# A change to a kernel

A Trainium2 kernel in Tile. Each change is traced through the code before it is run; then its result is given, and at the end why.

## The inputs

From the reference program:

~~~python
D_MODEL = 1024
BATCH = 1
SEQ = 1024
DEPTH = 1
D_MIX = D_MODEL
GDN_HEADS = 4
GDN_DK = 128
GDN_DV = 128
MLSTM_HEADS = 4
MLSTM_DK = 128
MLSTM_DV = 128
N_DIR = 2
CONV_K = 5
CHUNK = 64
PEER_HEADS = 8
PEER_NKEYS = 128
PEER_N = PEER_NKEYS * PEER_NKEYS
PEER_DKEY = 256
PEER_TOPK = 16
PEER_BLOCK = 128
EPS = 1e-6
GDN_QK = GDN_HEADS * GDN_DK
GDN_V = GDN_HEADS * GDN_DV
ML_QK = MLSTM_HEADS * MLSTM_DK
ML_V = MLSTM_HEADS * MLSTM_DV
SPLIT_SIZES = (GDN_QK, GDN_QK, GDN_V, GDN_V, N_DIR * GDN_HEADS, N_DIR * GDN_HEADS,
               ML_QK, ML_QK, ML_V, ML_V, N_DIR * MLSTM_HEADS, N_DIR * MLSTM_HEADS)
D_IN = sum(SPLIT_SIZES)
kernel_name = "hybrid_gdn_mlstm_peer_block"
_drawn_inputs = setup_inputs
def setup_inputs(seed: int = 0) -> dict:
    key = jax.random.key(seed)
    ks = jax.random.split(key, 20)
    f32 = jnp.float32
    nrm = lambda k, shp, sc: jax.random.normal(k, shp, f32) * sc
    dt = jnp.exp(jax.random.uniform(ks[5], (DEPTH, N_DIR, GDN_HEADS), f32,
                                    np.log(1e-3).astype(np.float32), np.log(1e-1).astype(np.float32)))
    return {
        "x": nrm(ks[0], (BATCH, SEQ, D_MODEL), 1.0),
        "norm1_g": 1.0 + nrm(ks[1], (DEPTH, D_MODEL), 0.02),
        "w_in": nrm(ks[2], (DEPTH, D_MODEL, D_IN), D_MODEL ** -0.5),
        "conv_w": nrm(ks[3], (DEPTH, 2 * GDN_QK + GDN_V, CONV_K), CONV_K ** -0.5),
        "gdn_a_log": jnp.log(jax.random.uniform(ks[4], (DEPTH, N_DIR, GDN_HEADS), f32, 1.0, 16.0)),
        "gdn_dt_bias": jnp.log(jnp.expm1(dt)),
        "gdn_norm_g": 1.0 + nrm(ks[6], (DEPTH, GDN_DV), 0.02),
        "mlstm_i_bias": nrm(ks[7], (DEPTH, N_DIR, MLSTM_HEADS), 0.1),
        "mlstm_f_bias": jax.random.uniform(ks[8], (DEPTH, N_DIR, MLSTM_HEADS), f32, 3.0, 6.0),
        "mlstm_norm_g": 1.0 + nrm(ks[9], (DEPTH, ML_V), 0.02),
        "w_out": nrm(ks[10], (DEPTH, D_MIX, D_MODEL), D_MIX ** -0.5),
        "norm2_g": 1.0 + nrm(ks[11], (DEPTH, D_MODEL), 0.02),
        "peer_wq": nrm(ks[12], (DEPTH, D_MODEL, PEER_HEADS * PEER_DKEY), D_MODEL ** -0.5),
        "peer_keys": nrm(ks[13], (DEPTH, PEER_HEADS, 2, PEER_NKEYS, PEER_DKEY // 2), (PEER_DKEY // 2) ** -0.5),
        "peer_u": nrm(ks[14], (DEPTH, PEER_N, D_MODEL), D_MODEL ** -0.5),
        "peer_v": nrm(ks[15], (DEPTH, PEER_N, D_MODEL), PEER_HEADS ** -0.5),
        "normf_g": 1.0 + nrm(ks[16], (D_MODEL,), 0.02),
    }
def setup_inputs(seed=0):
    import zlib
    import numpy as np
    out = dict(_drawn_inputs(seed))
    spreads = {}
    factors = {'gdn_norm_g': 35.623,
     'mlstm_i_bias': 7.752,
     'mlstm_norm_g': 41.871,
     'normf_g': 23.404,
     'norm2_g': 16.866}
    for name, (base, spread) in spreads.items():
        noise = np.random.default_rng([zlib.crc32(name.encode()), seed]).standard_normal(out[name].shape)
        drawn = base * np.exp(spread * noise) if base else spread * noise
        out[name] = __import__('jax').numpy.asarray(drawn.astype(out[name].dtype))
    for name, factor in factors.items():
        out[name] = (out[name] * factor).astype(out[name].dtype)
    return out
~~~

## The kernel

This version passes the check below. Parts that the changes do not touch are left out, as marked.

~~~python
import math
from contextlib import ExitStack
import concourse.bass as bass
import concourse.tile as tile
from concourse import mybir
from concourse._compat import with_exitstack
F32 = mybir.dt.float32
F32R = mybir.dt.float32r
I32 = mybir.dt.int32
U32 = mybir.dt.uint32
AF = mybir.ActivationFunctionType
OP = mybir.AluOpType
PSUM = bass.MemoryType.PSUM
P = 128
S = 1024
D = 1024
KD = D // P
NT = S // P
# ... lines 19 to 24 stand in the diff
NK = 128
PH = 8
HK = PH * TOPK
CAND = [(a, min(TOPK, TOPK // (a + 1))) for a in range(8)]
NCAND = sum(c for _, c in CAND) + 8
C_GQ, C_GK, C_GV, C_GZ, C_GA, C_GB, C_MQ, C_MK, C_MV, C_MO, C_MI, C_MF = (
    0, 512, 1024, 1536, 2048, 2056, 2064, 2576, 3088, 3600, 4112, 4120)
@with_exitstack
def kernel_body(ctx, tc, x, norm1_g, w_in, conv_w, gdn_a_log, gdn_dt_bias, gdn_norm_g,
                             mlstm_i_bias, mlstm_f_bias, mlstm_norm_g, w_out, norm2_g, peer_wq,
                             peer_keys, peer_u, peer_v, normf_g, out, dbg=None):
    nc = tc.nc
    V, A, G, T = nc.vector, nc.scalar, nc.gpsimd, nc.tensor
    dma = nc.sync.dma_start
    def scratch(name, shape, dt=F32):
        return nc.dram_tensor(name, shape, dt, kind="Internal").ap()
    def pool(stack, name, bufs=1, space=None):
        kw = {} if space is None else {"space": space}
        return stack.enter_context(tc.tile_pool(name=name, bufs=bufs, **kw))
    x2d = x.rearrange("b s d -> (b s) d")
    out2d = out.rearrange("b s d -> (b s) d")
    w_in2 = w_in.rearrange("l d c -> (l d) c")
    w_out2 = w_out.rearrange("l d c -> (l d) c")
    wq2 = peer_wq.rearrange("l d c -> (l d) c")
    keys = peer_keys.rearrange("l h p k d -> (l h p) k d")
    u_tab = peer_u.rearrange("l e d -> (l e) d")
# ... lines 51 to 59 stand in the diff
    with ExitStack() as st:
        tp = pool(st, "tmpc")
        pi = tp.tile([P, P], I32, name="pi")
        G.iota(pi, pattern=[[0, P]], base=0, channel_multiplier=1)
        ji = tp.tile([P, P], I32, name="ji")
        G.iota(ji, pattern=[[1, P]], base=0, channel_multiplier=0)
        dl = []
        for l in range(8):
            a = tp.tile([P, P], I32, name=f"a{l}")
            b = tp.tile([P, P], I32, name=f"b{l}")
            V.tensor_scalar(a, pi, l, None, op0=OP.logical_shift_right)
            V.tensor_scalar(b, ji, l, None, op0=OP.logical_shift_right)
            d_ = tp.tile([P, P], F32, name=f"d{l}")
            V.tensor_tensor(d_, a, b, op=OP.subtract)
            dl.append(d_)
        V.tensor_scalar(ident, dl[0], 0.0, None, op0=OP.is_equal)
        V.tensor_scalar(negm[:, 0], dl[0], 0.0, -BIG, op0=OP.is_gt, op1=OP.mult)
        V.tensor_scalar(negm[:, 1], dl[0], 0.0, -BIG, op0=OP.is_lt, op1=OP.mult)
        for l in range(7):
            same = tp.tile([P, P], F32, name=f"same{l}")
            V.tensor_scalar(same, dl[l + 1], 0.0, None, op0=OP.is_equal)
            for d, v in ((0, 1.0), (1, -1.0)):
                V.scalar_tensor_tensor(lvl[:, d, l], dl[l], v, same, op0=OP.is_equal, op1=OP.mult)
    def colvec(name, ap1d, n):
        t = cst.tile([P, n], F32, name=name)
# ... lines 85 to 96 stand in the diff
    gsc = scratch("gsc", [12, P, S])
    gat = scratch("gat", [4 * 8, S])
# ... lines 99 to 105 stand in the diff
        dma(raw, src[:, c0:c0 + n].rearrange("(k p) c -> p k c", p=P))
        hi = pl.tile([P, KD, n], F32R, name=f"{name}hi", bufs=bufs)
        lo = pl.tile([P, KD, n], F32R, name=f"{name}lo", bufs=bufs)
        A.copy(hi, raw)
        G.tensor_tensor(lo, raw, hi.bitcast(F32), op=OP.subtract)
        return hi, lo
    def mm3(ps, lh, ll, rh, rl, nk):
        k = 0
        for i in range(nk):
            for a, b in ((lh, rh), (lh, rl), (ll, rh)):
                T.matmul(ps, a(i), b(i), start=(k == 0), stop=(k == 3 * nk - 1))
                k += 1
    def rstd(pl, ssq, n, width, name):
        r = pl.tile([P, n], F32, name=name)
# ... lines 120 to 128 stand in the diff
                A.copy(dsth[:, 4 * q:4 * q + 4], ps)
                V.tensor_tensor(dstl[:, 4 * q:4 * q + 4], ps, dsth[:, 4 * q:4 * q + 4].bitcast(F32), op=OP.subtract)
            else:
                for j in range(4):
                    k = 4 * q + j
                    A.activation(dsth[:, k], ps[:, j], AF.Copy, scale=gcol[:, k:k + 1])
                    V.scalar_tensor_tensor(dstl[:, k], ps[:, j], gcol[:, k:k + 1], dsth[:, k].bitcast(F32),
                                           op0=OP.mult, op1=OP.subtract)
    st_m = ExitStack()
    mp = pool(st_m, "mp")
    mqT = mp.tile([P, NH, S], F32, name="mqT")
# ... lines 140 to 147 stand in the diff
    pr = pool(st_p, "pr")
    pp = pool(st_p, "pp", bufs=2, space=PSUM)
    hTh = pr.tile([P, KD, S], F32R, name="hTh")
    hTl = pr.tile([P, KD, S], F32R, name="hTl")
    st_f = ExitStack()
    fr = pool(st_f, "fr")
    for t in range(NT):
        xt = fr.tile([P, D], F32, name="xt", bufs=2)
        dma(xt, x2d[t * P:(t + 1) * P])
        sq = fr.tile([P, D], F32, name="sqj", bufs=1)
        ssq = fr.tile([P, 1], F32, name="ssq", bufs=2)
        A.activation(sq, xt, AF.Square, accum_out=ssq)
        r = fr.tile([P, 1], F32, name="r1", bufs=2)
        A.activation(r, ssq, AF.Sqrt, bias=epsc, scale=1.0 / D)
        V.reciprocal(r, r)
        V.tensor_scalar(xt, xt, r, None, op0=OP.mult)
        split_T(pp, xt, hTh[:, :, t * P:(t + 1) * P], hTl[:, :, t * P:(t + 1) * P], g1)
    def proj_T(wh, wl, w0, half):
        ps = pp.tile([P, 512], F32, name="psP", tag="pp")
        sl = slice(half * 512, half * 512 + 512)
        mm3(ps, lambda k: wh[:, k, w0:w0 + P], lambda k: wl[:, k, w0:w0 + P],
            lambda k: hTh[:, k, sl], lambda k: hTl[:, k, sl], KD)
        return ps, sl
    def proj_R(wh, wl, t):
        n = wh.shape[2]
        ps = pp.tile([P, 512], F32, name="psP", tag="pp")
        sl = slice(t * P, t * P + P)
        mm3(ps[:, :n], lambda k: hTh[:, k, sl], lambda k: hTl[:, k, sl],
            lambda k: wh[:, k], lambda k: wl[:, k], KD)
        return ps[:, :n]
    graw = fr.tile([P, KD, 32], F32, name="graw")
    dma(graw[:, :, 0:16], w_in2[:, C_GA:C_GA + 16].rearrange("(k p) c -> p k c", p=P))
    dma(graw[:, :, 16:32], w_in2[:, C_MI:C_MI + 16].rearrange("(k p) c -> p k c", p=P))
# ... lines 181 to 187 left out
    for half in range(2):
        ps, sl = proj_T(gwh, gwl, 0, half)
# ... lines 190 to 199 left out
    for j, b in enumerate((gdn_dt_bias, gdn_a_log, mlstm_i_bias, mlstm_f_bias)):
        src = bass.AP(tensor=b.tensor, offset=b.offset, ap=[[1, 8], [0, NT], [1, 1]])
# ... lines 202 to 217 left out
        A.activation(a, a, AF.Exp, scale=-1.0)
        A.activation(a, a, AF.Ln, bias=1.0)
        V.scalar_tensor_tensor(dst, src, 0.0, a, op0=OP.max, op1=OP.add)
# ... lines 221 to 234 left out
    A.activation(c_kd, Gc, AF.Exp, bias=Gl, scale=-1.0)
# ... lines 236 to 257 left out
    V.tensor_tensor(mwl, Bl, cal, op=OP.add)
# ... lines 259 to 262 left out
    for d in range(2):
        for j in range(2):
            dma(rec[32 * d:32 * d + 4, j],
                cols[j:j + 1, 32 * d:32 * d + 32].rearrange("o (h n) -> (o h) n", n=NT))
    V.tensor_tensor_scan(rec[0:4, 2], rec[0:4, 0], rec[0:4, 1], 0.0, OP.add, OP.max)
    V.tensor_tensor_scan(rec[32:36, 2, ::-1], rec[32:36, 0, ::-1], rec[32:36, 1, ::-1], 0.0, OP.add, OP.max)
    V.tensor_copy(rec[0:4, 3, 1:], rec[0:4, 2, :NT - 1])
    V.tensor_copy(rec[32:36, 3, :NT - 1], rec[32:36, 2, 1:])
    for d in range(2):
        dma(cols[2:3, 32 * d:32 * d + 32].rearrange("o (h n) -> (o h) n", n=NT), rec[32 * d:32 * d + 4, 3])
    mst = gtile("mst", 1)
    dma(mst, cols[2:3].rearrange("o u -> u o"))
    Mc = gtile("Mc")
    V.tensor_scalar(Mc, ca, mst, None, op0=OP.max)
# ... lines 277 to 280 left out
    A.activation(c_si, Mc, AF.Exp, bias=mst, scale=-1.0)
    c_em = gtile("c_em")
    V.tensor_tensor(c_em, Bc, Mc, op=OP.add)
    A.activation(c_em, c_em, AF.Exp, scale=-1.0)
    c_ws = gtile("c_ws")
    A.activation(c_ws, c_a, AF.Exp, bias=nMl)
    sold = last(c_si, "sold")
    dma(cols[3:4].rearrange("o u -> u o"), gte)
    dma(cols[4:5].rearrange("o u -> u o"), sold)
    for j in range(2):
        dma(gall[:, j], bass.AP(tensor=cols.tensor, offset=cols.offset + (3 + j) * NU, ap=[[0, P], [1, NU]]))
    for j, r in enumerate((Gc, c_be, Mc)):
        dma(rowb[j].rearrange("d h n c -> (d h n) c"), r)
    J_NG, J_KD, J_BE, J_EG, J_NBE, J_A, J_SI, J_EM = range(8)
    tcols = (c_nG, c_kd, c_be, c_eG, c_nbe, c_a, c_si, c_em)
    for q in range(2):
        ps = pp.tile([P, 4, NU], F32, name="psC", tag="pp")
# ... lines 298 to 304 stand in the diff
    def rows_bcast(pl, j, d, n, name):
        t = pl.tile([P, NH, P], F32, name=name)
        src = bass.AP(tensor=rowb.tensor, offset=rowb.offset + ((j * 2 + d) * NH * NT + n) * P,
                      ap=[[0, P], [NT * P, NH], [1, P]])
        dma(t, src)
        return t
    def units(d, n):
        return slice(d * 32 + n, d * 32 + 32, NT)
    def unit(d, h, n):
        return d * 32 + h * NT + n
    ksc = HD ** -0.5
    for dst, c0, sc in ((mqT, C_MQ, None), (mkT, C_MK, ksc)):
        for h in range(NH):
            wh, wl = split_w(wp, w_in2, c0 + h * P, P)
            for half in range(2):
                ps, sl = proj_T(wh, wl, 0, half)
                if sc is None:
                    A.copy(dst[:, h, sl], ps)
                else:
                    A.mul(dst[:, h, sl], ps, sc)
    st_w.close()
    st_w = ExitStack()
    wp = pool(st_w, "wp2")
    WC = 256
    for cc in range(512 // WC):
        wh, wl = split_w(wp, w_in2, C_MV + cc * WC, WC)
        for t in range(NT):
            ps = proj_R(wh, wl, t)
            A.copy(vaug[:, t, 2 * cc:2 * cc + 2, :HD], ps.rearrange("p (h e) -> p h e", e=HD))
    st_w.close()
    Cst = [None, None]
    for step in range(NT):
        for d in range(2):
# ... lines 338 to 374 left out
            pk = psM.tile([P, NH, P], F32, name="psQ")
# ... lines 376 to 385 left out
            else:
                for h in range(NH):
                    u = unit(d, h, n)
                    V.scalar_tensor_tensor(Cn[:, h], Cst[d][:, h], gall[:, 1, u:u + 1], pc[:, h, :HD + 1],
                                           op0=OP.mult, op1=OP.add)
            Cst[d] = Cn
    st_w = ExitStack()
    wp = pool(st_w, "wp3")
    for ct in range(12):
        wh, wl = split_w(wp, w_in2, C_GQ + ct * P, P)
        xp = wp.tile([P, S + 4], F32, name="xp", bufs=2)
        V.memset(xp[:, 0:2], 0.0)
        V.memset(xp[:, S + 2:], 0.0)
        for half in range(2):
            ps, sl = proj_T(wh, wl, 0, half)
            A.copy(xp[:, 2 + half * 512:2 + half * 512 + 512], ps)
        cv = wp.tile([P, S], F32, name="cv", bufs=2)
        V.tensor_scalar(cv, xp[:, 0:S], cw[:, ct, 0:1], None, op0=OP.mult)
        for j in range(1, 5):
            V.scalar_tensor_tensor(cv, xp[:, j:j + S], cw[:, ct, j:j + 1], cv, op0=OP.mult, op1=OP.add)
        A.activation(cv, cv, AF.Silu)
        dma(gsc[ct], cv)
    st_w.close()
    st_w = ExitStack()
    wp = pool(st_w, "wp4")
    for dst, c0, fn in ((zsc, C_GZ, AF.Silu), (osc, C_MO, AF.Sigmoid)):
        for cc in range(512 // WC):
            wh, wl = split_w(wp, w_in2, c0 + cc * WC, WC)
            for t in range(NT):
                ps = proj_R(wh, wl, t)
                zt = wp.tile([P, WC], F32, name="zt", bufs=1)
                A.activation(zt, ps, fn)
                dma(dst[t, :, cc * WC:cc * WC + WC], zt)
# ... lines 419 to 425 stand in the diff
    qT = gq.tile([P, NH, S], F32, name="qT")
    kT = gq.tile([P, NH, S], F32, name="kT")
    krow = gq.tile([P, NT, NH, HD], F32, name="krow")
    vrow = gq.tile([P, NT, NH, HD], F32, name="vrow")
    gw = pool(st_g, "gw", bufs=2)
    psI = pool(st_g, "psI", bufs=4, space=PSUM)
    psS = pool(st_g, "psS", bufs=4, space=PSUM)
    for ty in range(3):
        for h in range(NH):
            src = gw.tile([P, S], F32, name="gsrc")
            dma(src, gsc[ty * NH + h])
            for q in range(2):
                ps = psI.tile([P, 4, P], F32, name="psI")
                for j in range(4):
                    T.transpose(ps[:, j], src[:, (4 * q + j) * P:(4 * q + j + 1) * P], ident)
                if ty == 2:
                    A.copy(vrow[:, 4 * q:4 * q + 4, h], ps)
                    continue
                sq = gw.tile([P, 4, P], F32, name="sq")
                A.activation(sq, ps, AF.Square)
                ss = gw.tile([P, 4], F32, name="ss")
                V.tensor_reduce(ss, sq, axis=mybir.AxisListType.X, op=OP.add)
                A.activation(ss, ss, AF.Sqrt, bias=epsc)
                V.reciprocal(ss, ss)
# ... lines 450 to 454 left out
                V.tensor_tensor(rows, ps, ss[:, :, None].to_broadcast([P, 4, P]), op=OP.mult)
                pb = psS.tile([P, 4, P], F32, name="psS")
                for j in range(4):
                    T.transpose(pb[:, j], rows[:, j], ident)
# ... lines 459 to 461 left out
    for step in range(NT):
        for d in range(2):
# ... lines 464 to 491 left out
            for l in range(1, 7):
# ... lines 493 to 495 left out
                X = gw.tile([P, NH, P], F32, name="X")
                A.copy(X, px)
                pa = psI.tile([P, NH, P], F32, name="psI")
# ... lines 499 to 523 left out
            first = step < NT // 2
            if step:
                pqs = psS.tile([P, NH, P], F32, name="psS")
                for h in range(NH):
                    T.matmul(pqs[:, h], qT[:, h, cs], Sst[d][:, h], start=True, stop=True)
                for h in range(NH):
                    u = unit(d, h, n)
                    if first:
                        A.mul(o_acc[:, n, h], pqs[:, h], gcol[:, J_EG, u:u + 1])
                    else:
                        V.scalar_tensor_tensor(o_acc[:, n, h], pqs[:, h], gcol[:, J_EG, u:u + 1],
                                               o_acc[:, n, h], op0=OP.mult, op1=OP.add)
            po = psS.tile([P, NH, P], F32, name="psS")
            for h in range(NH):
                T.matmul(po[:, h], qkT[:, h], vn[:, h], start=True, stop=True)
            if step:
                V.tensor_tensor(o_acc[:, n], po, o_acc[:, n], op=OP.add)
            else:
                V.tensor_copy(o_acc[:, n], po)
            if step == NT - 1:
                continue
            kd = gw.tile([P, NH, P], F32, name="kd")
            G.tensor_tensor(kd, krow[:, n], cbc(J_KD), op=OP.mult)
            pu = psS.tile([P, NH, P], F32, name="psS")
            for h in range(NH):
                T.matmul(pu[:, h], kd[:, h], vn[:, h], start=True, stop=True)
            Sn = gw.tile([P, NH, P], F32, name=f"S{d}")
            if step == 0:
                A.copy(Sn, pu)
            else:
                for h in range(NH):
                    u = unit(d, h, n)
                    V.scalar_tensor_tensor(Sn[:, h], Sst[d][:, h], gall[:, 0, u:u + 1], pu[:, h],
# ... lines 557 to 563 stand in the diff
        pp = pool(st, "pp2", bufs=4, space=PSUM)
        g2b = wo.tile([P, D], F32, name="g2b")
        dma(g2b, bass.AP(tensor=norm2_g.tensor, offset=norm2_g.offset, ap=[[0, P], [1, D]]))
        wohl = []
        for c in range(2):
            wohl.append(split_w(wo, w_out2, c * 512, 512, "wo"))
        for t in range(NT):
            y = wo.tile([P, 2, NH, HD], F32, name="y", bufs=2)
            for i, (src, gsrc) in enumerate(((o_acc, zsc), (h_acc, osc))):
                gt = wo.tile([P, 512], F32, name="gt", bufs=2)
                dma(gt, gsrc[t])
                sq = wo.tile([P, NH, HD], F32, name="sq", bufs=1)
                A.activation(sq, src[:, t], AF.Square)
                ss = wo.tile([P, NH], F32, name="ss", bufs=2)
                V.tensor_reduce(ss, sq, axis=mybir.AxisListType.X, op=OP.add)
                A.activation(ss, ss, AF.Sqrt, bias=epsc, scale=1.0 / HD)
                V.reciprocal(ss, ss)
                V.tensor_tensor(y[:, i], src[:, t], ss[:, :, None].to_broadcast([P, NH, HD]), op=OP.mult)
                V.tensor_tensor(y[:, i], y[:, i], gt.rearrange("p (h e) -> p h e", e=HD), op=OP.mult)
            yh = wo.tile([P, KD, P], F32R, name="yh", bufs=2)
            yl = wo.tile([P, KD, P], F32R, name="yl", bufs=2)
            split_T(pp, y.rearrange("p a h e -> p (a h e)"), yh, yl, gy)
            xt = wo.tile([P, D], F32, name="xt", bufs=2)
            dma(xt, x2d[t * P:(t + 1) * P])
            for c in range(2):
                ps = pp.tile([P, 512], F32, name="psO", tag="pp")
                mm3(ps, lambda k: yh[:, k], lambda k: yl[:, k],
                    lambda k: wohl[c][0][:, k], lambda k: wohl[c][1][:, k], KD)
                V.tensor_tensor(xt[:, c * 512:c * 512 + 512], ps, xt[:, c * 512:c * 512 + 512], op=OP.add)
            dma(x2sc[t * P:(t + 1) * P], xt)
            sq = wo.tile([P, D], F32, name="sq2", bufs=1)
            ssq = wo.tile([P, 1], F32, name="ssq", bufs=2)
            A.activation(sq, xt, AF.Square, accum_out=ssq)
            A.activation(ssq, ssq, AF.Sqrt, bias=epsc, scale=1.0 / D)
            V.reciprocal(ssq, ssq)
# ... lines 599 to 736 stand in the diff
_OUTS = [((1, S, D), 'float32')]
def kernel(**inputs):
    import numpy as _np
    import concourse.bacc as _bacc
    import concourse.tile as _tile
    from concourse.bass_utils import run_bass_kernel_spmd as _run
    nc = _bacc.Bacc("TRN2", target_bir_lowering=False, num_devices=1)
    arrays, args = {}, []
    for name in _INS:
        a = _np.ascontiguousarray(inputs[name])
        arrays[f"in_{name}_dram"] = a
        args.append(nc.dram_tensor(f"in_{name}_dram", a.shape, mybir.dt.from_np(a.dtype), kind="ExternalInput").ap())
    for i, (shape, dtype) in enumerate(_OUTS):
        dt = mybir.dt.from_np(_np.dtype(dtype))
        args.append(nc.dram_tensor(f"out_{i}_dram", shape, dt, kind="ExternalOutput").ap())
# ... lines 752 to 755 left out
~~~

## The check

Each version is built for the chip and then run in the instruction-level simulator with its race detector on. The run must end, and the outputs must be finite and agree with the reference within bounds. A version can fail by a data race, a semaphore race, a deadlock, NaN or inf, wrong values, a read of memory that it has not written, or a refusal by the build. The simulator fills memory that was never written with NaN and refuses most reads of bytes that still belong to an earlier tile. Tile gives a tile its slot at its first write; tiles of one tag take their slots in the order in which the code first writes them, while other ready work may be reordered; a deadlock over slots is found when the kernel is built.

## Change 1, to the kernel above

~~~diff
--- before.py
+++ after.py
@@ -19,6 +19,8 @@
 NH = 4
 HD = 128
 NU = 2 * NH * NT
+NA = 3
+NB = NT - NA
 EPS = 1e-6
 BIG = 1e30
 TOPK = 16
@@ -51,9 +53,11 @@
     v_tab = peer_v.rearrange("l e d -> (l e) d")
     cst = pool(ctx, "cst")
     ident = cst.tile([P, P], F32, name="ident")
-    negm = cst.tile([P, 2, P], F32, name="negm")
-    lvl = cst.tile([P, 2, 7, P], F32, name="lvl")
-    ones = cst.tile([P, P], F32, name="ones")
+    st_acc = ExitStack()
+    csp = pool(st_acc, "csp")
+    negm = csp.tile([P, 2, P], F32, name="negm")
+    lvl = csp.tile([P, 2, 7, P], F32, name="lvl")
+    ones = csp.tile([P, P], F32, name="ones")
     V.memset(ones, 1.0)
     epsc = cst.tile([P, 1], F32, name="epsc")
     V.memset(epsc, EPS)
@@ -85,12 +89,12 @@
         dma(t, ap1d.rearrange("(k p) -> p k", p=P))
         return t
     g1 = colvec("g1", norm1_g.rearrange("l d -> (l d)"), KD)
-    gy = cst.tile([P, KD], F32, name="gy")
+    gy = csp.tile([P, KD], F32, name="gy")
     gng = gdn_norm_g.rearrange("l d -> (l d)")
     for h in range(NH):
         dma(gy[:, h:h + 1], gng.rearrange("(k p) -> p k", p=P))
     dma(gy[:, NH:], mlstm_norm_g.rearrange("l (k p) -> p (l k)", p=P))
-    cw = cst.tile([P, 12, 5], F32, name="cw")
+    cw = csp.tile([P, 12, 5], F32, name="cw")
     dma(cw, conv_w.rearrange("l (t p) k -> p (l t) k", p=P))
     zsc = scratch("zsc", [NT, P, 512])
     osc = scratch("osc", [NT, P, 512])
@@ -99,7 +103,7 @@
     rowb = scratch("rowb", [3, 2, NH, NT, P])
     cols = scratch("cols", [6, NU])
     x2sc = scratch("x2sc", [S, D])
-    acc = pool(ctx, "acc")
+    acc = pool(st_acc, "acc")
     h_acc = acc.tile([P, NT, NH, HD], F32, name="h_acc")
     def split_w(pl, src, c0, n, name="w", bufs=2):
         raw = pl.tile([P, KD, n], F32, name=f"{name}raw", bufs=1)
@@ -120,9 +124,9 @@
         A.activation(r, ssq, AF.Sqrt, bias=epsc, scale=1.0 / width)
         V.reciprocal(r, r)
         return r
-    def split_T(pp, src, dsth, dstl, gcol=None):
+    def split_T(pp, src, dsth, dstl, gcol=None, tag="pp"):
         for q in range(2):
-            ps = pp.tile([P, 4, P], F32, name="psT", tag="pp")
+            ps = pp.tile([P, 4, P], F32, name="psT", tag=tag)
             for j in range(4):
                 T.transpose(ps[:, j], src[:, (4 * q + j) * P:(4 * q + j + 1) * P], ident)
             if gcol is None:
@@ -140,8 +144,8 @@
     mkT = mp.tile([P, NH, S], F32, name="mkT")
     vaug = mp.tile([P, NT, NH, HD + 1], F32, name="vaug")
     V.memset(vaug[:, :, :, HD:], 1.0)
-    gcol = cst.tile([P, 8, NU], F32, name="gcol")
-    gall = cst.tile([P, 2, NU], F32, name="gall")
+    gcol = csp.tile([P, 8, NU], F32, name="gcol")
+    gall = csp.tile([P, 2, NU], F32, name="gall")
     mw = pool(st_m, "mw", bufs=2)
     psM = pool(st_m, "psM", bufs=2, space=PSUM)
     st_p = ExitStack()
@@ -298,7 +302,7 @@
         for j in range(4):
             T.transpose(ps[:, j], tcols[4 * q + j], ident[:NU, :NU])
         V.tensor_copy(gcol[:, 4 * q:4 * q + 4], ps)
-    wsc = cst.tile([P, NU], F32, name="wsc")
+    wsc = csp.tile([P, NU], F32, name="wsc")
     ps = pp.tile([P, 4, NU], F32, name="psC", tag="pp")
     T.transpose(ps[:, 0], c_ws, ident[:NU, :NU])
     V.tensor_copy(wsc, ps[:, 0])
@@ -419,7 +423,8 @@
     st_w.close()
     st_p.close()
     st_m.close()
-    acc2 = pool(ctx, "acc2")
+    st_acc2 = ExitStack()
+    acc2 = pool(st_acc2, "acc2")
     o_acc = acc2.tile([P, NT, NH, HD], F32, name="o_acc")
     st_g = ExitStack()
     gq = pool(st_g, "gq")
@@ -557,7 +562,6 @@
                                            op0=OP.mult, op1=OP.add)
             Sst[d] = Sn
     st_g.close()
-    st_r = ExitStack()
     h2sc = scratch("h2sc", [S, D])
     with ExitStack() as st:
         wo = pool(st, "wo")
@@ -599,138 +603,269 @@
             h2 = wo.tile([P, D], F32, name="h2", bufs=2)
             V.scalar_tensor_tensor(h2, xt, ssq, g2b, op0=OP.mult, op1=OP.mult)
             dma(h2sc[t * P:(t + 1) * P], h2)
+    st_acc2.close()
+    st_acc.close()
+    TB = NB * P
+    HB = TB // 2
+    pg = pool(ctx, "pg")
+    h2Th = pg.tile([P, KD, TB], F32R, name="h2Th")
+    h2Tl = pg.tile([P, KD, TB], F32R, name="h2Tl")
+    h2A = [pg.tile([P, D], F32, name=f"h2A{t}", bufs=1) for t in range(1)]
+    idxA = pg.tile([P, NA, HK], I32, name="idxA")
+    gateA = pg.tile([P, NA, HK], F32, name="gateA")
+    gth = pool(ctx, "gth", bufs=6)
     scs = scratch("scs", [NT, P, 2 * PH, NK])
+    st_k = ExitStack()
+    tk = pool(st_k, "tk")
+    iotr = tk.tile([P, P], F32, name="iotr")
+    G.iota(iotr, pattern=[[1, P]], base=0, channel_multiplier=0, allow_small_or_imprecise_dtypes=True)
+    iot = iotr[:, :NCAND]
+    iT = tk.tile([P, TB], F32, name="iT")
+    jT = tk.tile([P, TB], F32, name="jT")
+    gT = tk.tile([P, TB], F32, name="gT")
+    psK = pool(st_k, "psK", bufs=2, space=PSUM)
+    def router(t0, nt, hh, hl):
+        with ExitStack() as st:
+            wo = pool(st, "wqp")
+            nh = 2 if nt * P > 512 else 1
+            w = nt * P // nh
+            for t in range(nt):
+                h2 = wo.tile([P, D], F32, name="h2", bufs=2)
+                dma(h2, h2sc[(t0 + t) * P:(t0 + t + 1) * P])
+                split_T(psK, h2, hh[:, :, t * P:(t + 1) * P], hl[:, :, t * P:(t + 1) * P], tag="psq")
+            for c4 in range(8):
+                wh, wl = split_w(wo, wq2, c4 * 256, 256, "wq", bufs=1)
+                sct = wo.tile([P, nt, 2, NK], F32, name="sct", bufs=2)
+                for i in range(2):
+                    hp = c4 * 2 + i
+                    ky = wo.tile([P, NK], F32, name="ky", bufs=2)
+                    dma(ky, keys[hp])
+                    pk = psK.tile([P, NK], F32, name="pk")
+                    T.transpose(pk, ky, ident)
+                    kyT = wo.tile([P, NK], F32, name="kyT", bufs=2)
+                    A.copy(kyT, pk)
+                    qy = wo.tile([P, nt * P], F32, name="qy", bufs=2)
+                    for half in range(nh):
+                        ps = psK.tile([P, 512], F32, name="psq")
+                        sl = slice(half * w, half * w + w)
+                        mm3(ps[:, :w], lambda k: wh[:, k, i * P:i * P + P], lambda k: wl[:, k, i * P:i * P + P],
+                            lambda k: hh[:, k, sl], lambda k: hl[:, k, sl], KD)
+                        A.copy(qy[:, sl], ps[:, :w])
+                    for q in range(0, nt, 4):
+                        n = min(4, nt - q)
+                        ps = psK.tile([P, 4, NK], F32, name="pss")
+                        for j in range(n):
+                            t = q + j
+                            T.matmul(ps[:, j], qy[:, t * P:t * P + P], kyT, start=True, stop=True)
+                        V.tensor_copy(sct[:, q:q + n, i], ps[:, :n])
+                for t in range(nt):
+                    dma(scs[t0 + t, :, c4 * 2:c4 * 2 + 2], sct[:, t])
+    def topk(t):
+        sc = tk.tile([P, 2 * PH, NK], F32, name="sc", bufs=1)
+        dma(sc, scs[t])
+        v = tk.tile([P, 2 * PH, TOPK], F32, name="v", bufs=2)
+        ix = tk.tile([P, 2 * PH, TOPK], U32, name="ix", bufs=2)
+        def top16(src, n, vv, ii):
+            V.max(vv[:, 0:8], src)
+            V.max_index(ii[:, 0:8], vv[:, 0:8], src)
+            tmp = tk.tile([P, NK], F32, name="tk", bufs=2)
+            V.match_replace(tmp[:, :n], vv[:, 0:8], src, -3.0e38)
+            V.max(vv[:, 8:16], tmp[:, :n])
+            V.max_index(ii[:, 8:16], vv[:, 8:16], tmp[:, :n])
+        for hp in range(2 * PH):
+            top16(sc[:, hp], NK, v[:, hp], ix[:, hp])
+        ixf = tk.tile([P, PH, 2, TOPK], F32, name="ixf", bufs=2)
+        V.tensor_copy(ixf, ix.rearrange("p (h a) k -> p h a k", a=2))
+        V.tensor_scalar(ixf[:, :, 0], ixf[:, :, 0], float(NK), None, op0=OP.mult)
+        cand = tk.tile([P, PH, NCAND], F32, name="cand", bufs=2)
+        cix = tk.tile([P, PH, NCAND], F32, name="cix", bufs=2)
+        for dst, s4 in ((cand, v.rearrange("p (h a) k -> p h a k", a=2)), (cix, ixf)):
+            o = 0
+            for a, c in CAND:
+                V.tensor_tensor(dst[:, :, o:o + c], s4[:, :, 0, a:a + 1].to_broadcast([P, PH, c]),
+                                s4[:, :, 1, 0:c], op=OP.add)
+                o += c
+            V.tensor_tensor(dst[:, :, o:o + 8], s4[:, :, 0, 8:16],
+                            s4[:, :, 1, 0:1].to_broadcast([P, PH, 8]), op=OP.add)
+        best = tk.tile([P, PH, TOPK], F32, name="best", bufs=2)
+        pos = tk.tile([P, PH, TOPK], U32, name="pos", bufs=2)
+        for h in range(PH):
+            top16(cand[:, h], NCAND, best[:, h], pos[:, h])
+        posf = tk.tile([P, PH, TOPK], F32, name="posf", bufs=2)
+        V.tensor_copy(posf, pos)
+        idf = tk.tile([P, HK], F32, name="idf", bufs=2)
+        junk = tk.tile([P, NCAND], F32, name="junk", bufs=2)
+        for h in range(PH):
+            for k in range(TOPK):
+                V.scalar_tensor_tensor(junk, iot, posf[:, h, k:k + 1], cix[:, h], op0=OP.is_equal,
+                                       op1=OP.mult, accum_out=idf[:, h * TOPK + k:h * TOPK + k + 1])
+        if t < NA:
+            idx, gate = idxA[:, t], gateA[:, t].rearrange("p (h k) -> p h k", k=TOPK)
+        else:
+            idx = tk.tile([P, HK], I32, name="idx", bufs=2)
+            gate = tk.tile([P, PH, TOPK], F32, name="gate", bufs=2)
+        V.tensor_copy(idx, idf)
+        V.tensor_tensor(gate, best, best[:, :, 0:1].to_broadcast([P, PH, TOPK]), op=OP.subtract)
+        A.activation(gate, gate, AF.Exp)
+        gs = tk.tile([P, PH], F32, name="gs", bufs=2)
+        V.tensor_reduce(gs, gate, axis=mybir.AxisListType.X, op=OP.add)
+        V.reciprocal(gs, gs)
+        V.tensor_tensor(gate, gate, gs[:, :, None].to_broadcast([P, PH, TOPK]), op=OP.mult)
+        if t >= NA:
+            ij = tk.tile([P, 2, HK], I32, name="ij", bufs=2)
+            V.tensor_scalar(ij[:, 0], idx, 7, None, op0=OP.logical_shift_right)
+            V.tensor_scalar(ij[:, 1], idx, NK - 1, None, op0=OP.bitwise_and)
+            ijf = tk.tile([P, 2, HK], F32, name="ijf", bufs=2)
+            V.tensor_copy(ijf, ij)
+            sl = slice((t - NA) * P, (t - NA + 1) * P)
+            ps = psK.tile([P, 4, P], F32, name="pss")
+            T.transpose(ps[:, 0], ijf[:, 0], ident)
+            T.transpose(ps[:, 1], ijf[:, 1], ident)
+            T.transpose(ps[:, 2], gate.rearrange("p h k -> p (h k)"), ident)
+            A.copy(iT[:, sl], ps[:, 0])
+            A.copy(jT[:, sl], ps[:, 1])
+            A.copy(gT[:, sl], ps[:, 2])
     with ExitStack() as st:
-        wo = pool(st, "wqp")
-        pp = pool(st, "pp3", bufs=2, space=PSUM)
-        h2Th = wo.tile([P, KD, S], F32R, name="h2Th")
-        h2Tl = wo.tile([P, KD, S], F32R, name="h2Tl")
-        for t in range(NT):
-            h2 = wo.tile([P, D], F32, name="h2", bufs=2)
-            dma(h2, h2sc[t * P:(t + 1) * P])
-            split_T(pp, h2, h2Th[:, :, t * P:(t + 1) * P], h2Tl[:, :, t * P:(t + 1) * P])
-        for c4 in range(4):
-            wh, wl = split_w(wo, wq2, c4 * 512, 512, "wq", bufs=1)
-            sct = wo.tile([P, NT, 4, NK], F32, name="sct", bufs=1)
-            for i in range(4):
-                hp = c4 * 4 + i
-                ky = wo.tile([P, NK], F32, name="ky", bufs=2)
-                dma(ky, keys[hp])
-                pk = pp.tile([P, NK], F32, name="pk")
-                T.transpose(pk, ky, ident)
-                kyT = wo.tile([P, NK], F32, name="kyT", bufs=2)
-                A.copy(kyT, pk)
-                qy = wo.tile([P, S], F32, name="qy", bufs=2)
+        ra = pool(st, "ra")
+        hAh = ra.tile([P, KD, NA * P], F32R, name="hAh")
+        hAl = ra.tile([P, KD, NA * P], F32R, name="hAl")
+        router(0, NA, hAh, hAl)
+    for t in range(NA):
+        topk(t)
+    router(NA, NB, h2Th, h2Tl)
+    for t in range(NA, NT):
+        topk(t)
+    gd = scratch("gd", [NK, NK, TB])
+    with ExitStack() as st:
+        gb = pool(st, "gb")
+        for b in range(NB):
+            stage = gb.tile([P, NK, P], F32, name="stage", bufs=1)
+            for q in range(P // 4):
+                ps = psK.tile([P, 4, NK], F32, name="psq")
+                for j in range(4):
+                    t = b * P + q * 4 + j
+                    at = gb.tile([P, NK], F32, name="at", bufs=6)
+                    bt = gb.tile([P, NK], F32, name="bt", bufs=6)
+                    V.tensor_scalar(at, iotr, iT[:, t:t + 1], gT[:, t:t + 1], op0=OP.is_equal, op1=OP.mult)
+                    (V if t % 2 else G).tensor_scalar(bt, iotr, jT[:, t:t + 1], None, op0=OP.is_equal)
+                    T.matmul(ps[:, j], bt, at, start=True, stop=True)
+                A.copy(stage[:, :, q * 4:q * 4 + 4].rearrange("p i t -> p t i"), ps)
+            for i0 in range(0, NK, 32):
+                dma(gd[i0:i0 + 32, :, b * P:(b + 1) * P].rearrange("i j t -> j i t"), stage[:, i0:i0 + 32])
+    st_k.close()
+    pe = pool(ctx, "pe")
+    gfb = pe.tile([P, D], F32, name="gfb")
+    dma(gfb, bass.AP(tensor=normf_g.tensor, offset=normf_g.offset, ap=[[0, P], [1, D]]))
+    junk = pe.tile([P, D], F32, name="junkd")
+    oacc = pe.tile([P, NB, D], F32, name="oacc")
+    def finish(t, ac):
+        xt = gth.tile([P, D], F32, name="g")
+        dma(xt, x2sc[t * P:(t + 1) * P])
+        V.tensor_tensor(ac, xt, ac, op=OP.add)
+        ssq = pe.tile([P, 1], F32, name="ssq", bufs=2)
+        A.activation(xt, ac, AF.Square, accum_out=ssq)
+        A.activation(ssq, ssq, AF.Sqrt, bias=epsc, scale=1.0 / D)
+        V.reciprocal(ssq, ssq)
+        V.scalar_tensor_tensor(ac, ac, ssq, gfb, op0=OP.mult, op1=OP.mult)
+        dma(out2d[t * P:(t + 1) * P], ac)
+    acts, accs = {}, {}
+    def gather(tab, t, k):
+        g = gth.tile([P, D], F32, name="g")
+        G.indirect_dma_start(out=g, out_offset=None, in_=tab,
+                             in_offset=bass.IndirectOffsetOnAxis(ap=idxA[:, t, k:k + 1], axis=0))
+        return g
+    def dot(t, k):
+        if k == 0:
+            dma(h2A[0], h2sc[t * P:(t + 1) * P])
+            acts[t] = pe.tile([P, HK], F32, name="act", bufs=2)
+        g = gather(u_tab, t, k)
+        V.tensor_tensor_reduce(out=junk, in0=g, in1=h2A[0], op0=OP.mult, op1=OP.add, scale=1.0,
+                               scalar=0.0, accum_out=acts[t][:, k:k + 1])
+        if k == HK - 1:
+            A.activation(acts[t], acts[t], AF.Gelu)
+            V.tensor_tensor(acts[t], acts[t], gateA[:, t], op=OP.mult)
+    def comb(t, k):
+        if k == 0:
+            accs[t] = pe.tile([P, D], F32, name="ac", bufs=1)
+        g = gather(v_tab, t, k)
+        w = acts[t][:, k:k + 1]
+        if k == 0:
+            V.tensor_scalar(accs[t], g, w, None, op0=OP.mult)
+        else:
+            V.scalar_tensor_tensor(accs[t], g, w, accs[t], op0=OP.mult, op1=OP.add)
+        if k == HK - 1:
+            finish(t, accs[t])
+    steps = []
+    for t in range(NA + 1):
+        for k in range(HK):
+            if t < NA:
+                steps.append((dot, t, k))
+            if t > 0:
+                steps.append((comb, t - 1, k))
+    de = pool(ctx, "de")
+    psT = pool(ctx, "psT", bufs=2, space=PSUM)
+    psA = pool(ctx, "psA", bufs=2, space=PSUM)
+    psO = pool(ctx, "psO", bufs=2, space=PSUM)
+    GRP = 4
+    done = 0
+    ring = []
+    for i in range(NK):
+        until = (i + 1) * len(steps) // NK
+        for f, t, k in steps[done:until]:
+            f(t, k)
+        done = until
+        ur = de.tile([P, D], F32, name="ur", bufs=2)
+        dma(ur, u_tab[i * P:(i + 1) * P])
+        uh = de.tile([P, KD, P], F32R, name="uh", bufs=2)
+        ul = de.tile([P, KD, P], F32R, name="ul", bufs=2)
+        for q in range(2):
+            ps = psT.tile([P, 4, P], F32, name="psT")
+            for j in range(4):
+                T.transpose(ps[:, j], ur[:, (4 * q + j) * P:(4 * q + j + 1) * P], ident)
+            A.copy(uh[:, 4 * q:4 * q + 4], ps)
+            V.tensor_tensor(ul[:, 4 * q:4 * q + 4], ps, uh[:, 4 * q:4 * q + 4].bitcast(F32), op=OP.subtract)
+        pa = psA.tile([P, 2, 512], F32, name="pa")
+        for k in range(KD):
+            for n, (a, b) in enumerate(((uh, h2Th), (uh, h2Tl), (ul, h2Th))):
                 for half in range(2):
-                    ps = pp.tile([P, 512], F32, name="psq")
-                    sl = slice(half * 512, half * 512 + 512)
-                    mm3(ps, lambda k: wh[:, k, i * P:i * P + P], lambda k: wl[:, k, i * P:i * P + P],
-                        lambda k: h2Th[:, k, sl], lambda k: h2Tl[:, k, sl], KD)
-                    A.copy(qy[:, sl], ps)
-                for q in range(2):
-                    ps = pp.tile([P, 4, NK], F32, name="pss")
-                    for j in range(4):
-                        t = 4 * q + j
-                        T.matmul(ps[:, j], qy[:, t * P:t * P + P], kyT, start=True, stop=True)
-                    V.tensor_copy(sct[:, 4 * q:4 * q + 4, i], ps)
-            for t in range(NT):
-                dma(scs[t, :, c4 * 4:c4 * 4 + 4], sct[:, t])
-    st_r.close()
-    with ExitStack() as st:
-        pe = pool(st, "pe")
-        gth = pool(st, "gth", bufs=10)
-        gfb = pe.tile([P, D], F32, name="gfb")
-        dma(gfb, bass.AP(tensor=normf_g.tensor, offset=normf_g.offset, ap=[[0, P], [1, D]]))
-        iot = pe.tile([P, NCAND], F32, name="iot")
-        G.iota(iot, pattern=[[1, NCAND]], base=0, channel_multiplier=0, allow_small_or_imprecise_dtypes=True)
-        def topk(t):
-            sc = pe.tile([P, 2 * PH, NK], F32, name="sc", bufs=2)
-            dma(sc, scs[t])
-            v = pe.tile([P, 2 * PH, TOPK], F32, name="v", bufs=2)
-            ix = pe.tile([P, 2 * PH, TOPK], U32, name="ix", bufs=2)
-            def top16(src, n, vv, ii):
-                V.max(vv[:, 0:8], src)
-                V.max_index(ii[:, 0:8], vv[:, 0:8], src)
-                tmp = pe.tile([P, NK], F32, name="tk", bufs=2)
-                V.match_replace(tmp[:, :n], vv[:, 0:8], src, -3.0e38)
-                V.max(vv[:, 8:16], tmp[:, :n])
-                V.max_index(ii[:, 8:16], vv[:, 8:16], tmp[:, :n])
-            for hp in range(2 * PH):
-                top16(sc[:, hp], NK, v[:, hp], ix[:, hp])
-            ixf = pe.tile([P, PH, 2, TOPK], F32, name="ixf", bufs=2)
-            V.tensor_copy(ixf, ix.rearrange("p (h a) k -> p h a k", a=2))
-            V.tensor_scalar(ixf[:, :, 0], ixf[:, :, 0], float(NK), None, op0=OP.mult)
-            cand = pe.tile([P, PH, NCAND], F32, name="cand", bufs=2)
-            cix = pe.tile([P, PH, NCAND], F32, name="cix", bufs=2)
-            for dst, s4 in ((cand, v.rearrange("p (h a) k -> p h a k", a=2)), (cix, ixf)):
-                o = 0
-                for a, c in CAND:
-                    V.tensor_tensor(dst[:, :, o:o + c], s4[:, :, 0, a:a + 1].to_broadcast([P, PH, c]),
-                                    s4[:, :, 1, 0:c], op=OP.add)
-                    o += c
-                V.tensor_tensor(dst[:, :, o:o + 8], s4[:, :, 0, 8:16],
-                                s4[:, :, 1, 0:1].to_broadcast([P, PH, 8]), op=OP.add)
-            best = pe.tile([P, PH, TOPK], F32, name="best", bufs=2)
-            pos = pe.tile([P, PH, TOPK], U32, name="pos", bufs=2)
-            for h in range(PH):
-                top16(cand[:, h], NCAND, best[:, h], pos[:, h])
-            posf = pe.tile([P, PH, TOPK], F32, name="posf", bufs=2)
-            V.tensor_copy(posf, pos)
-            idf = pe.tile([P, HK], F32, name="idf", bufs=2)
-            junk = pe.tile([P, NCAND], F32, name="junk", bufs=2)
-            for h in range(PH):
-                for k in range(TOPK):
-                    V.scalar_tensor_tensor(junk, iot, posf[:, h, k:k + 1], cix[:, h], op0=OP.is_equal,
-                                           op1=OP.mult, accum_out=idf[:, h * TOPK + k:h * TOPK + k + 1])
-            idx = pe.tile([P, HK], I32, name="idx", bufs=2)
-            V.tensor_copy(idx, idf)
-            gate = pe.tile([P, PH, TOPK], F32, name="gate", bufs=2)
-            V.tensor_tensor(gate, best, best[:, :, 0:1].to_broadcast([P, PH, TOPK]), op=OP.subtract)
-            A.activation(gate, gate, AF.Exp)
-            gs = pe.tile([P, PH], F32, name="gs", bufs=2)
-            V.tensor_reduce(gs, gate, axis=mybir.AxisListType.X, op=OP.add)
-            V.reciprocal(gs, gs)
-            V.tensor_tensor(gate, gate, gs[:, :, None].to_broadcast([P, PH, TOPK]), op=OP.mult)
-            return idx, gate
-        def gather(tab, idx, k):
-            g = gth.tile([P, D], F32, name="g")
-            G.indirect_dma_start(out=g, out_offset=None, in_=tab,
-                                 in_offset=bass.IndirectOffsetOnAxis(ap=idx[:, k:k + 1], axis=0))
-            return g
-        def dots(t, idx):
-            h2 = pe.tile([P, D], F32, name="h2", bufs=2)
-            dma(h2, h2sc[t * P:(t + 1) * P])
-            act = pe.tile([P, HK], F32, name="act", bufs=2)
-            junk = pe.tile([P, D], F32, name="junk2", bufs=1)
-            for k in range(HK):
-                g = gather(u_tab, idx, k)
-                V.tensor_tensor_reduce(out=junk, in0=g, in1=h2, op0=OP.mult, op1=OP.add, scale=1.0,
-                                       scalar=0.0, accum_out=act[:, k:k + 1])
-            return act
-        def combine(t, idx, gate, act):
-            A.activation(act, act, AF.Gelu)
-            V.tensor_tensor(act, act, gate.rearrange("p h k -> p (h k)"), op=OP.mult)
-            xt = pe.tile([P, D], F32, name="xt", bufs=2)
-            dma(xt, x2sc[t * P:(t + 1) * P])
-            ac = pe.tile([P, D], F32, name="ac", bufs=2)
-            for k in range(HK):
-                g = gather(v_tab, idx, k)
-                if k == 0:
-                    V.tensor_scalar(ac, g, act[:, k:k + 1], None, op0=OP.mult)
+                    T.matmul(pa[:, half, :HB], a[:, k], b[:, k, half * HB:half * HB + HB],
+                             start=(k == 0 and n == 0), stop=(k == KD - 1 and n == 2))
+        ge = de.tile([P, TB], F32, name="ge", bufs=2)
+        A.activation(ge.rearrange("p (a b) -> p a b", b=HB), pa[:, :, :HB], AF.Gelu)
+        gt = de.tile([P, TB], F32, name="gt", bufs=2)
+        dma(gt, gd[i])
+        V.tensor_tensor(ge, ge, gt, op=OP.mult)
+        wh = de.tile([P, TB], F32R, name="wh", bufs=GRP + 1)
+        wl = de.tile([P, TB], F32R, name="wl", bufs=GRP + 1)
+        A.copy(wh, ge)
+        G.tensor_tensor(wl, ge, wh.bitcast(F32), op=OP.subtract)
+        vr = de.tile([P, D], F32, name="vr", bufs=1)
+        dma(vr, v_tab[i * P:(i + 1) * P])
+        vh = de.tile([P, D], F32R, name="vh", bufs=GRP)
+        vl = de.tile([P, D], F32R, name="vl", bufs=GRP)
+        A.copy(vh, vr)
+        G.tensor_tensor(vl, vr, vh.bitcast(F32), op=OP.subtract)
+        ring.append((wh, wl, vh, vl))
+        if len(ring) < GRP:
+            continue
+        for t in range(NB):
+            for c in range(2):
+                po = psO.tile([P, 512], F32, name="po")
+                tl, cl = slice(t * P, t * P + P), slice(c * 512, c * 512 + 512)
+                m = 0
+                for wh, wl, vh, vl in ring:
+                    for a, b in ((wh, vh), (wh, vl), (wl, vh)):
+                        T.matmul(po, a[:, tl], b[:, cl], start=(m == 0), stop=(m == 3 * GRP - 1))
+                        m += 1
+                if i < GRP:
+                    V.tensor_copy(oacc[:, t, cl], po)
                 else:
-                    V.scalar_tensor_tensor(ac, g, act[:, k:k + 1], ac, op0=OP.mult, op1=OP.add)
-            V.tensor_tensor(xt, xt, ac, op=OP.add)
-            sq = pe.tile([P, D], F32, name="sq", bufs=1)
-            ssq = pe.tile([P, 1], F32, name="ssq", bufs=2)
-            A.activation(sq, xt, AF.Square, accum_out=ssq)
-            A.activation(ssq, ssq, AF.Sqrt, bias=epsc, scale=1.0 / D)
-            V.reciprocal(ssq, ssq)
-            V.scalar_tensor_tensor(xt, xt, ssq, gfb, op0=OP.mult, op1=OP.mult)
-            dma(out2d[t * P:(t + 1) * P], xt)
-        for t in range(NT):
-            idx, gate = topk(t)
-            act = dots(t, idx)
-            combine(t, idx, gate, act)
+                    V.tensor_tensor(oacc[:, t, cl], po, oacc[:, t, cl], op=OP.add)
+        ring = []
+    for f, t, k in steps[done:]:
+        f(t, k)
+    for t in range(NB):
+        finish(NA + t, oacc[:, t])
 _INS = ['x', 'norm1_g', 'w_in', 'conv_w', 'gdn_a_log', 'gdn_dt_bias', 'gdn_norm_g', 'mlstm_i_bias',
         'mlstm_f_bias', 'mlstm_norm_g', 'w_out', 'norm2_g', 'peer_wq', 'peer_keys', 'peer_u', 'peer_v',
         'normf_g']
~~~

### Trace

1. The diff, in order.
   - Constants NA=3, NB=5.
   - New stack `st_acc` with pool `csp`. `negm`, `lvl`, `ones`, `gy`, `cw`, `gcol`, `gall` and `wsc` move there, and `acc` joins that stack.
   - `split_T` gains `tag`.
   - `acc2` moves to `st_acc2`, and `st_r` is dropped. Both stacks close after the output projection.
   - New pools `pg`, `tk` and `psK`; `gth` moves to `ctx` and goes from 10 slots to 6.
   - `router` and `topk` work on subsets of token tiles.
   - One-hot matmuls build `gd` in DRAM.
   - The tail interleaves gathers for tiles 0-2 with a dense pass over all experts for tiles 3-7 (`de`, `psT`, `psA`, `psO`), then `finish`.

2. Are moved constants read after `st_acc.close()`? `gy` is last read by `split_T(pp, y..., gy)` in the output projection. `gcol` and `gall` are last read in the GDN loop, and `cw` in the conv. The tail uses `ident`, `epsc` and its own `iotr`, and the first two remain in `cst`. Nesting is csp, acc, (mp, mw, pr, ... closed), acc2, (gq closed), wo closed, acc2 closed, acc and csp closed: last in, first out. Nothing on `ctx` is opened between them in the printed lines.

3. PSUM banks. `psK` has tags psq, pk and pss with 2 slots each: 6 banks. `split_T(..., tag="psq")` shares psq with [P,512] tiles, both 2048 bytes. After `st_k.close()`: psT 2, psO 2, and psA [P,2,512] at 4096 bytes is 2 banks x 2 slots = 4. That makes exactly 8.

4. SBUF, final phase, per partition.
   - cst is about 576 bytes in the printed tiles.
   - pg: 20480+20480+4096+1536+1536 = 48128. gth: 24576.
   - pe: 4096+4096+20480+1024+4096+64 = 33856.
   - de: ur, uh and ul 24576; ge and gt 10240; wh and wl 25600; vr 4096; vh and vl 32768; sum 97280.
   - Total about 204416, against about 208 KiB: over 8 KiB spare.

   The earlier peaks with `pg` open: pg+gth+tk is near 111 KiB; `router` adds about 50 KiB and `ra` 24 KiB, while `gb` adds about 70 KiB (stage alone 64 KiB). Both stay under 190 KiB.

5. Router indices. For nt=3: nh=1, w=384. For nt=5: 640>512 gives nh=2, w=320, covering columns 0-319 and 320-639 of `qy`. The score loop for nt=5 runs q=0 with n=4 and q=4 with n=1; it copies `ps[:, :n]`, so unwritten PSUM columns are not read. hp = c4*2+i runs 0..15, using weight columns c4*256+i*128 = hp*128. `scs[t0+t, :, c4*2:c4*2+2]` fills all 16 rows for each of the 8 tiles before the matching `topk`.

6. Are `idxA` and `gateA` written before use? `topk(0..2)` writes `idxA[:, t]` and, through the rearranged view, `gateA[:, t]`. `dot` and `comb` read only t<3. For t≥3 `idx` and `gate` are fresh tiles. `idx>>7` and `idx&127` give i and j from i*128+j, at most 16383, exact in fp32. Transposes write `ps[:, 0..2]`, and exactly those three are copied. Columns (t-3)*128 fill 0..639 of iT, jT and gT.

7. Orientation of `gd`. For token t, `at[slot, i]` = (i match)*gate and `bt[slot, j]` = (j match). `T.matmul(ps[:, j], bt, at)` gives rows j and columns i. The copy writes stage[j, i, t] through "p i t -> p t i", matching ps [P, 4, NK]. All 32 q fill 128 tokens, and each DMA writes `gd[i, j, t]` from partition j. Duplicates of an expert would add, as the sparse sum does. Operands are SBUF for GpSimd (`iotr`, `jT`, `bt`), both pointer scalars of `at` are fp32, and only A reads the PSUM tile. Descriptors: 128x32 runs of 512 bytes, 256 per engine, far below the 65,535 that the Trainium skill's DMA page sets.

8. Dense pass. `ur` holds rows i*128+j. The transposes give uh[d, k, j], so `pa` is [j, token] with K=d. Do the two halves disturb each other's `start`? Half 0 is in one bank and half 1 in the next, each 320 columns. The Trainium skill's PSUM page says a first matmul clears bits only in its own bank and quadrants, so interleaved groups in separate banks keep their sums. Each half starts at k=0,n=0 and ends at k=7,n=2. The Gelu reads `pa[:, :, :HB]` as [P,2,320], the shape of the rearranged `ge`. Then `gd[i]` [j, token] multiplies it, and `po[token, c]` sums over j. Left at the default, zeros in `gd` cancel unselected experts, provided Gelu is finite. norm2_g near 17 with u at D^-0.5 gives dots of order 17, with tails below 100: finite.

9. Ring slots. Trips i=0,1,2 append and `continue`. Trip 3 makes 4 entries, runs 12 matmuls per po, stops at m=11, then clears. wh and wl have 5 slots, vh and vl 4. The fifth vh is first written at i=4, after the group's last reader in code order. `if i < GRP` is true at i=3 only, where `oacc` is first written for all 5 tiles and both halves; i=7 adds. The last group is at i=127, so 128/4 groups all complete. Inner loops rebind wh, wl, t, k and c but not i.

10. Sparse interleave. steps has 3*128 dots and 3*128 combs = 768, 6 per trip, `until`=768 at i=127, so nothing is left over. At t=1 the order is dot(1,0), comb(0,0), ... `act` has 2 slots: dot(2,0) needs slot 0, whose last reader comb(0,127) precedes it in code. comb(0,0) follows dot(0,127), where Gelu and gate are applied. `ac` with 1 slot: comb(1,0) follows `finish(0, ...)`.

11. Does the shared "g" tag deadlock or race? A gather takes a free slot, and every earlier g tile has its last use earlier in code. `finish` takes a g slot for xt, read by V, overwritten by A as Square's output, then free. Pool also carries wl and vl subtractions, which wait only on A results of the same trip. Every wait points to earlier code, so no cycle forms. `h2A[0]` is rewritten by DMA at dot(1,0), after dot(0,127) read it; it is one tile, so the tracked write-after-read orders them. `junk` is written and never read, on V alone.

12. DRAM hazards: gd writes precede `dma(gt, gd[i])`, scs and h2sc are written and read on the same named tensors, and Tile derives waits from access history. Output rows: finish(0..2) and finish(3+t) for t=0..4 cover all 8 tiles once.

13. Names: the pool name "wqp" is opened twice, sequentially, each under its own `with`; nothing printed makes that a conflict. `topk`'s local `junk` does not alias the outer one. `psK` is used inside `router` after its definition.

14. Weighing: the riskiest new access is the vh/vl ring at four slots with group-of-four readers, closed by `ring = []` after the last matmul before the next `vh` write. The Pool `is_equal` with a pointer scalar and the repeated pool name are residual builder risks. Nothing found produces a failure, so the forecast is a pass.

Verdict before the run: it passes the check (chance of passing: 83 in 100).

### Result

The version passed the check.

## Why change 1 passed

A near version was refused by the build:

~~~text
ValueError: Not enough space for pool "de" with 95 kb per partition, max_allocated=0 in MemoryType.SB. There was 91.6875 kb per partition left
  Pool allocated at kernel.py:45
  line 887, in kernel: kernel_body(tc, *args)
~~~

From that version to this one:

~~~diff
--- before.py
+++ after.py
@@ -54,7 +54,9 @@
     cst = pool(ctx, "cst")
     ident = cst.tile([P, P], F32, name="ident")
-    negm = cst.tile([P, 2, P], F32, name="negm")
-    lvl = cst.tile([P, 2, 7, P], F32, name="lvl")
-    ones = cst.tile([P, P], F32, name="ones")
+    st_acc = ExitStack()
+    csp = pool(st_acc, "csp")
+    negm = csp.tile([P, 2, P], F32, name="negm")
+    lvl = csp.tile([P, 2, 7, P], F32, name="lvl")
+    ones = csp.tile([P, P], F32, name="ones")
     V.memset(ones, 1.0)
     epsc = cst.tile([P, 1], F32, name="epsc")
@@ -88,10 +90,10 @@
         return t
     g1 = colvec("g1", norm1_g.rearrange("l d -> (l d)"), KD)
-    gy = cst.tile([P, KD], F32, name="gy")
+    gy = csp.tile([P, KD], F32, name="gy")
     gng = gdn_norm_g.rearrange("l d -> (l d)")
     for h in range(NH):
         dma(gy[:, h:h + 1], gng.rearrange("(k p) -> p k", p=P))
     dma(gy[:, NH:], mlstm_norm_g.rearrange("l (k p) -> p (l k)", p=P))
-    cw = cst.tile([P, 12, 5], F32, name="cw")
+    cw = csp.tile([P, 12, 5], F32, name="cw")
     dma(cw, conv_w.rearrange("l (t p) k -> p (l t) k", p=P))
     zsc = scratch("zsc", [NT, P, 512])
@@ -102,5 +104,4 @@
     cols = scratch("cols", [6, NU])
     x2sc = scratch("x2sc", [S, D])
-    st_acc = ExitStack()
     acc = pool(st_acc, "acc")
     h_acc = acc.tile([P, NT, NH, HD], F32, name="h_acc")
@@ -144,6 +145,6 @@
     vaug = mp.tile([P, NT, NH, HD + 1], F32, name="vaug")
     V.memset(vaug[:, :, :, HD:], 1.0)
-    gcol = cst.tile([P, 8, NU], F32, name="gcol")
-    gall = cst.tile([P, 2, NU], F32, name="gall")
+    gcol = csp.tile([P, 8, NU], F32, name="gcol")
+    gall = csp.tile([P, 2, NU], F32, name="gall")
     mw = pool(st_m, "mw", bufs=2)
     psM = pool(st_m, "psM", bufs=2, space=PSUM)
@@ -302,5 +303,5 @@
             T.transpose(ps[:, j], tcols[4 * q + j], ident[:NU, :NU])
         V.tensor_copy(gcol[:, 4 * q:4 * q + 4], ps)
-    wsc = cst.tile([P, NU], F32, name="wsc")
+    wsc = csp.tile([P, NU], F32, name="wsc")
     ps = pp.tile([P, 4, NU], F32, name="psC", tag="pp")
     T.transpose(ps[:, 0], c_ws, ident[:NU, :NU])
~~~

The deciding point is SBUF in the final phase, when `de` opens on top of `cst`, `pg`, `gth` and `pe`. `de` needs 24576 + 10240 + 25600 + 4096 + 32768 = 97280 bytes, the 95 kb of the near version's message, which found only 91.6875 kb (93888 bytes) left: 3392 bytes short.

In the near version `negm`, `lvl`, `ones`, `gy`, `cw`, `gcol`, `gall` and `wsc` stood in `cst`, which lives on `ctx` to the end. They take 1024 + 7168 + 512 + 32 + 256 (`cw`, padded from 240) + 2048 + 512 + 256 = 11808 bytes, of which `lvl` is most. Here they are in `csp`, opened on `st_acc`, and `st_acc.close()` comes before `pg` opens. That returns the 11808 bytes: about 8400 are left over after `de`.

Here the close also comes after the last reader. `gy` is last read by `split_T` in the output projection and the printed tail names none of the eight. The stack order also holds: `csp` opens before `acc`, and both close together.

The deciding rule, that a pool must fit in what the open pools leave, comes from the message; the Trainium skill's SBUF page gives about 208 KiB usable per partition.

The trace in hindsight. The forecast was right, and step 4 decided it: 576 + 48128 + 24576 + 33856 + 97280 = 204416, over 8 KiB under about 208 KiB. The message implies about 8400, so "over 8 KiB spare" stands. Step 2 supplied the other half, the closing order.

Step 11 is false in "wait only on A results of the same trip": `wl` also reads `ge`, last written by `V.tensor_tensor`, `vl` reads `vr` from a DMA, and a reused slot waits for matmuls of the earlier group. These all point to earlier code, so its finding holds.

Step 2 did not name the readers of `negm`, `lvl`, `ones` and `wsc`; most of that code is left out. The build and the simulator pass settle the repeated pool name and the Pool `is_equal` doubt of step 14 for the checker; a chip run is not run.

To carry over. When a change adds a large late pool, add up in bytes every pool still open there, including constants whose last reader is long past. Where constants move to a pool that closes earlier, check that the close follows their last reader.
